# A change to a kernel

A Trainium2 kernel in Tile. Each change is traced through the code before it is run; then its result is given, and at the end why.

## The inputs

From the reference program:

~~~python
D_MODEL = 1024
BATCH = 1
SEQ = 256
DEPTH = 2
D_FF = 2816
EPS = 1e-6
FOURIER_GROUPS = 8
FOURIER_GROUP_DIM = 128
FOURIER_WIDTH = FOURIER_GROUPS * FOURIER_GROUP_DIM
DIL_PAIRS = ((128, 1), (512, 4), (2048, 16))
DIL_HEADS_PER_GROUP = 2
DIL_HEAD_DIM = 64
DIL_HEADS = DIL_HEADS_PER_GROUP * len(DIL_PAIRS)
DIL_WIDTH = DIL_HEADS * DIL_HEAD_DIM
DIL_OUT_WIDTH = DIL_HEADS_PER_GROUP * DIL_HEAD_DIM
DIFF_HEADS = 4
DIFF_HEAD_DIM = 64
DIFF_QK_WIDTH = DIFF_HEADS * 2 * DIFF_HEAD_DIM
DIFF_V_DIM = 2 * DIFF_HEAD_DIM
DIFF_V_WIDTH = DIFF_HEADS * DIFF_V_DIM
SUBLN_EPS = 1e-5
Q_BLOCK = 128
IN_WIDTH = FOURIER_WIDTH + 3 * DIL_WIDTH + 2 * DIFF_QK_WIDTH + DIFF_V_WIDTH
N_BRANCHES = 3
NUM_BUCKETS = 32
MAX_DISTANCE = 1024
N_BIAS_HEADS = DIL_HEADS + DIFF_HEADS
NEG_INF = -1e30
DEPTH_2 = 1
MOBA_HEADS = 8
MOBA_HEAD_DIM = 128
MOBA_WIDTH = MOBA_HEADS * MOBA_HEAD_DIM
MOBA_BLOCK = 256
MOBA_TOPK = 3
MOBA_QCHUNK = 32
ROPE_DIM = MOBA_HEAD_DIM // 4
ROPE_THETA = 500000.0
def setup_inputs(seed=0):
    out = dict(first_inputs(seed))
    for name, value in second_inputs(seed + 1).items():
        if name != "x":
            out[name + "_2"] = value
    return out
def setup_inputs(seed=0):
    import zlib
    import numpy as np
    out = dict(_drawn_inputs(seed))
    spreads = {}
    factors = {}
    for name, (base, spread) in spreads.items():
        noise = np.random.default_rng([zlib.crc32(name.encode()), seed]).standard_normal(out[name].shape)
        drawn = base * np.exp(spread * noise) if base else spread * noise
        out[name] = jnp.asarray(drawn.astype(out[name].dtype))
    for name, factor in factors.items():
        out[name] = (out[name] * factor).astype(out[name].dtype)
    return out
~~~

## The kernel

This version passes the check below. Parts that the changes do not touch are left out, as marked.

~~~python
import math
import numpy as np
import concourse.bacc as bacc
import concourse.bass as bass
import concourse.tile as tile
from concourse import mybir
from concourse.bass_utils import run_bass_kernel_spmd
FT = mybir.dt.float32
FR = mybir.dt.float32r
I32 = mybir.dt.int32
AF = mybir.ActivationFunctionType
OP = mybir.AluOpType
AX = mybir.AxisListType
PSUM = bass.MemoryType.PSUM
S, D, L = 256, 1024, 2
DFF = 2816
# ... lines 17 to 22 stand in the diff
    return [(w, k, c0, c1) for k in range(lo, hi)]
def first_interleaved(w, blocks):
    return [ks(w, 4 * h, 4 * h + 4, a, b) for h in range(2) for a, b in blocks]
def ffn_chunks(g, u, d):
    out = []
    for j in range(6):
        a, b = 512 * j, min(512 * j + 512, DFF)
        if j == 0:
            out += [ks(w, 4 * h, 4 * h + 4, a, b) for h in range(2) for w in (g, u)]
        elif j < 5:
            out += [ks(w, 4 * h, 4 * h + 4, a, b) for w in (g, u) for h in range(2)]
        else:
# ... lines 35 to 43 left out
def mixer_chunks(l):
# ... lines 45 to 51 left out
    out.append([(b, 0, 0, 512), (b, 0, 512, 1024)])
# ... lines 53 to 55 left out
def second_chunks():
# ... lines 57 to 61 left out
    out.append(ks(w, 0, 8, 6144, 6272))
# ... lines 63 to 77 left out
def constants():
    f = np.float32
    c = {}
    c["ident"] = np.eye(128, dtype=f)
# ... lines 82 to 119 left out
    c["fold"] = np.concatenate([np.eye(64, dtype=f)] * 2)
    c["before"] = (s < t).astype(f)
    c["slots"] = np.ascontiguousarray(np.broadcast_to(np.arange(SL, dtype=f), (128, SL)))
# ... lines 123 to 126 left out
def layout(a):
    o = {}
    parts = []
    for ch in dense_chunks():
        rows = [a[w][l][128 * k:128 * k + 128, c0:c1] for (w, l), k, c0, c1 in ch]
        parts.append(np.concatenate(rows, 1).ravel())
    o["dense"] = np.concatenate(parts)
    o["ada"] = np.ascontiguousarray(a["w_ada_2"][0].reshape(8, 128, 6, 1024).transpose(2, 0, 1, 3))
# ... lines 135 to 142 left out
    o["exp_bias_out"] = np.ascontiguousarray(a["b_exp_out_2"][0])
    o["x"] = np.ascontiguousarray(a["x"][0].reshape(2, 128, D).transpose(1, 0, 2))
# ... lines 145 to 158 left out
    o["router"] = np.ascontiguousarray(a["w_router_2"][0].reshape(8, 128, NE).transpose(1, 0, 2))
    o["b_router"] = np.ascontiguousarray(a["b_router_2"][0])
    o["final_norm"] = np.ascontiguousarray(a["final_norm_w_2"])
    o.update(constants())
    return {"d_" + k: v for k, v in o.items()}
def build(tc, I, out, tap=None, stop=None, start=None):
    nc = tc.nc
    I = {k[2:]: v for k, v in I.items()}
    V, A, T, G, SP = nc.vector, nc.scalar, nc.tensor, nc.gpsimd, nc.sync
# ... lines 168 to 176 left out
    def bcast_row(ap, n, off=0):
        return bass.AP(tensor=ap.tensor, offset=ap.offset + off, ap=[[0, 128], [1, n]])
    def rep(ap, n, axis):
        dims = [list(d) for d in ap.ap]
        dims.insert(axis, [0, n])
        return bass.AP(tensor=ap.tensor, offset=ap.offset, ap=dims)
    opened = {}
    def enter(name, bufs, **kw):
        p = pool(name, bufs, **kw)
        opened[name] = p
        return p.__enter__()
    def leave(*names):
        for n in names:
            opened.pop(n).__exit__(None, None, None)
    con = enter("con", 1)
# ... lines 192 to 195 left out
    x = con.tile([128, 2, D], FT, name="x")
    for t in range(2):
        SP.dma_start(x[:, t], I["x"][:, t])
    ident = const("ident", I["ident"], [128, 128])
    gains = const("gains", I["gains"], [128, 6, 8])
    ones = con.tile([128, 128], FT, name="ones")
    V.memset(ones, 1.0)
    mhalf = con.tile([128, 8], FT, name="mhalf")
    V.memset(mhalf, -0.5)
    table = tc.dram_tile([10, 512], FT, name="table")
    tables = tc.dram_tile([128, 5120], FT, name="tables")
    poswgt = tc.dram_tile([2, 128, 2, NE], FT, name="poswgt")
    mods = tc.dram_tile([4, D], FT, name="mods")
    class Stream:
        def __init__(self, chunks, raw, hl, names, ahead=2):
            self.ch, self.raw, self.hl = chunks, raw, hl
            self.nraw, self.ahead = names, ahead
# ... lines 213 to 223 stand in the diff
        def convert(self):
            i = self.c
            r, w = self.R.pop(i), self.ch[i][1]
            h = self.hl.tile([128, 2048], FR, name="wh")
            lo = self.hl.tile([128, 2048], FR, name="wl")
            A.activation(h[:, :w], r[:, :w], AF.Copy)
            V.tensor_tensor(lo[:, :w], r[:, :w], h[:, :w], OP.subtract)
# ... lines 231 to 242 stand in the diff
            return self.C.pop(self.u - 1)
    def split(hi, lo, src, scale=None):
        if scale is None:
            A.activation(hi, src, AF.Copy)
            V.tensor_tensor(lo, src, hi, OP.subtract)
        else:
            A.activation(hi, src, AF.Copy, scale=scale)
            V.scalar_tensor_tensor(lo, src, scale, hi, op0=OP.mult, op1=OP.subtract)
    def prod(ps, xh, xl, wh, wl, start, stop_):
        T.matmul(ps, lhsT=xh, rhs=wh, start=start, stop=False)
        T.matmul(ps, lhsT=xh, rhs=wl, start=False, stop=False)
        T.matmul(ps, lhsT=xl, rhs=wh, start=False, stop=stop_)
    def mm_tok(ps, X, W, pieces, w, last, mid=None):
        xh, xl = X
        wh, wl = W
        for t in range(2):
            if t == 1 and mid:
                mid()
            for k, o in pieces:
                sl = slice(128 * t, 128 * t + 128)
                prod(ps[t][:, :w], xh[:, k, sl], xl[:, k, sl], wh[:, o:o + w], wl[:, o:o + w],
                     k == 0, k == last)
    def rms_power(o, ss, scale, eps):
        V.tensor_scalar(o, ss, scale, eps, op0=OP.mult, op1=OP.add)
        n = o.shape[-1]
        G.tensor_tensor(o, o, mhalf[:, :n], op=OP.pow)
    try:
        dense = []
        off = 0
        for ch in dense_chunks():
            w = width(ch)
            dense.append((bass.AP(tensor=I["dense"].tensor, offset=I["dense"].offset + off, ap=[[w, 128], [1, w]]), w))
            off += 128 * w
        for e in range(NE + 1):
            for j in range(4):
                if e < NE:
                    dense += [(I["exp_in"][e, j, h], 2048) for h in range(2)]
                if e:
                    dense.append((I["exp_out"][e - 1, j // 2, j % 2], 2048))
        raw = enter("raw", RAW)
# ... lines 283 to 291 stand in the diff
        psT = enter("psT", 2, space=PSUM)
        def bank(name="mm"):
            return psA.tile([128, 512], FT, name=name, tag="mm")
        def tbank(name="tp"):
            return psT.tile([128, 512], FT, name=name, tag="tp")
        def two(tile_, k):
            return tile_[:, k:k + 2].rearrange("p a b -> p (a b)")
        def chunk4(h, w=512):
            return [(4 * h + i, w * i) for i in range(4)]
        ada = {"cols": con.tile([128, 2, 8], FT, name="ada_cols")}
        def side_steps():
# ... lines 303 to 315 left out
            V.tensor_tensor(dm, p[:10, :], dm, OP.add)
# ... lines 317 to 321 left out
            def load(i):
                if i < 96:
                    s, k = divmod(i, 8)
                    tiles[i] = adp.tile([128, 512], FT, name="ada_w")
                    SP.dma_start(tiles[i], I["ada"][s // 2, k][:, 512 * (s % 2):512 * (s % 2) + 512])
            load(0)
            load(1)
            for s in range(12):
                acc = ad1.tile([128, 512], FT, name="ada_acc")
                for k in range(8):
                    w = tiles.pop(8 * s + k)
                    if k == 0:
                        V.tensor_scalar(acc, w, c[:, 0:1], None, op0=OP.mult)
                    else:
                        V.scalar_tensor_tensor(acc, w, c[:, k:k + 1], acc, op0=OP.mult, op1=OP.add)
# ... lines 337 to 339 left out
                if s < 4:
# ... lines 341 to 344 left out
                    V.tensor_tensor(ada["cols"][:, s // 2, sl], p[:, :4], bc[:, s // 2, sl], OP.add)
                else:
# ... lines 347 to 350 left out
                    V.tensor_tensor(row, p[0:1, :], row, OP.add)
                    G.dma_start(mods[s // 2 - 2:s // 2 - 1, sl], row)
                yield
        def new_xt():
            return (xtp.tile([128, 8, S], FR, name="xth"), xtp.tile([128, 8, S], FR, name="xtl"))
        def turned(src, k, n=2):
            p = tbank()
            for i in range(n):
                for t in range(2):
                    T.transpose(p[:, 256 * i + 128 * t:256 * i + 128 * t + 128],
                                src[:, t, 128 * (k + i):128 * (k + i) + 128], ident)
            return p
        def make_xt(X, src, half, gcol=None):
            for k in (4 * half, 4 * half + 2):
                p = turned(src, k)
                if gcol is None:
                    split(two(X[0], k), two(X[1], k), p)
                else:
                    for i in range(2):
                        split(X[0][:, k + i], X[1][:, k + i], p[:, 256 * i:256 * i + 256],
# ... lines 371 to 376 left out
        def rms_of(ss, eps, name="rstd", pre=None):
            r = sm.tile([128, 2], FT, name=name)
            V.tensor_tensor(r, ss[:, 0:2], ss[:, 2:4], OP.add)
            if pre is not None:
                for _ in range(2):
                    V.tensor_tensor(r, r, pre, OP.mult)
            rms_power(r, r, 1.0 / D, eps)
            return r
        class Norm:
            def __init__(self, gcol):
                self.g = gcol
                self.X = new_xt()
                self.ss = sm.tile([128, 4], FT, name="ss")
            def half(self, h):
                make_xt(self.X, x, h, self.g)
# ... lines 392 to 394 left out
        def ffn(norm, next_gain):
            X = norm.X
            with pool("ffn", 1) as fp, pool("ffw", 2) as fw:
                hT = (fp.tile([128, 22, S], FR, name="hth"), fp.tile([128, 22, S], FR, name="htl"))
                pend = None
                def turn(j, w, h):
                    for c in range(0, w // 128, 2):
                        p = turned(h, c)
                        split(two(hT[0], 4 * j + c), two(hT[1], 4 * j + c), p)
                for j in range(6):
# ... lines 405 to 407 left out
                    def silu():
                        for t in range(2):
                            A.activation(s[:, t, :w], pg[t][:, :w], AF.Silu, scale=norm.r[:, t:t + 1])
                    def step(ps, lo, n):
                        mm_tok(ps, X, get(), [(lo + i, w * i) for i in range(n)], w, 7)
                    if j == 0:
                        step(pg, 0, 4)
                        norm.half(1)
                        pu = [bank("u") for _ in range(2)]
                        step(pu, 0, 4)
                        step(pg, 4, 4)
                        silu()
                        step(pu, 4, 4)
                    elif j < 5:
                        step(pg, 0, 4)
                        turn(*pend)
                        step(pg, 4, 4)
                        silu()
                        pu = [bank("u") for _ in range(2)]
                        step(pu, 0, 4)
                        step(pu, 4, 4)
                    else:
                        step(pg, 0, 8)
                        turn(*pend)
                        silu()
                        pu = [bank("u") for _ in range(2)]
                        step(pu, 0, 8)
# ... lines 435 to 441 left out
                for c in range(11):
                    W = get()
                    part = tiles[4 * c:4 * c + 4]
                    for n in range(2):
# ... lines 446 to 451 left out
                        if pcs[-1][0] == 21:
                            sl = slice(512 * n, 512 * n + 512)
                            for t in range(2):
                                V.scalar_tensor_tensor(x[:, t, sl], ps[t], 0.5, x[:, t, sl],
                                                       op0=OP.mult, op1=OP.add)
                    if c == 0:
                        turn(*pend)
# ... lines 459 to 461 left out
        class Steps:
            def __init__(self, units):
                self.units, self.live = list(units), []
            def step(self):
                if self.units:
                    self.live.append(self.units.pop(0))
                for u in list(self.live):
                    if next(u, "end") == "end":
                        self.live.remove(u)
                return bool(self.units or self.live)
        def mixer(l, norm, next_gain):
            X = norm.X
            lam_init = 0.8 - 0.6 * math.exp(-0.3 * l)
            mp = enter("mx", 1)
# ... lines 476 to 485 left out
            sg = mp.tile([128, 1], FT, name="subln")
            G.dma_start(sg, I["subln"][:, l])
            fo = enter("fourier", 1)
            fw = enter("fouw", 2)
# ... lines 490 to 493 left out
            ds_ = (fo.tile([128, 2, 256], FR, name="dsh"), fo.tile([128, 2, 256], FR, name="dsl"))
            dc_ = (fo.tile([128, 256], FR, name="dch"), fo.tile([128, 256], FR, name="dcl"))
            ain = (fo.tile([128, 2, D], FR, name="ah"), fo.tile([128, 2, D], FR, name="al"))
            def after_first():
                norm.half(1)
                dg = sm.tile([128, 2, 128], FT, name="diag")
                for t in range(2):
                    V.tensor_scalar(dg[:, t], ident, norm.r[:, t:t + 1], None, op0=OP.mult)
# ... lines 502 to 544 left out
            for g in range(0, 14, 2):
                W = get()
# ... lines 547 to 566 left out
            zb = enter("zb", 2)
# ... lines 568 to 581 left out
            def dil_unit(s, qt):
# ... lines 583 to 585 left out
                lo = aw.tile([128, 3, 256], FT, name="dlog", tag="lo")
# ... lines 587 to 605 left out
                po = bank("dpv")
# ... lines 607 to 612 left out
            def diff_unit(h, qt):
# ... lines 614 to 619 left out
                lo = aw.tile([128, 2, 256], FT, name="flog", tag="lo")
# ... lines 621 to 641 left out
                po = bank("fpv")
# ... lines 643 to 739 left out
        def second_mixer():
            p2 = enter("p2", 1)
# ... lines 742 to 751 left out
            xg = s0.tile([128, 2, D], FT, name="xg", tag="oa")
            ss = s0.tile([128, 4], FT, name="ssx")
            sg = s0.tile([128, 4], FT, name="ssg")
# ... lines 755 to 764 left out
            X = new_xt()
# ... lines 766 to 803 left out
            def turn():
                if pend:
                    nat, dst, n = pend.pop(0)
                    for c in (0, 2):
                        p = turned(nat, c)
                        A.activation(two(dst, 4 * n + c), p, AF.Copy)
# ... lines 810 to 824 left out
            for dst in (kT, mv):
                for n in range(2):
# ... lines 827 to 833 left out
                    else:
                        for t in range(2):
                            A.activation(mv[:, t, 512 * n:512 * n + 512], ps[t], AF.Copy)
            turn()
            tap("mqT", qT)
            mw = enter("mobaw", 2)
            sc = 128 ** -0.5
            def moba_unit(h):
# ... lines 842 to 845 left out
                V.tensor_tensor(e[:, 0:128], p[:, 0:128], causal, OP.add)
                V.tensor_copy(e[:, 128:256], p[:, 128:256])
                V.tensor_tensor(e[:, 256:384], p[:, 256:384], causal, OP.add)
                f = mw.tile([128, 8], FT, name="mf")
                V.tensor_reduce(f[:, 0:1], e[:, 0:128], axis=AX.X, op=OP.max, negate=True)
                V.tensor_reduce(f[:, 1:2], e[:, 128:384], axis=AX.X, op=OP.max, negate=True)
                V.tensor_scalar(f[:, 0:2], f[:, 0:2], sc, None, op0=OP.mult)
                A.activation(e[:, 0:128], e[:, 0:128], AF.Exp, scale=sc, bias=f[:, 0:1], accum_out=f[:, 2:3])
                A.activation(e[:, 128:384], e[:, 128:384], AF.Exp, scale=sc, bias=f[:, 1:2], accum_out=f[:, 3:4])
# ... lines 855 to 857 left out
                for i in range(3):
                    T.transpose(pt[:, 128 * i:128 * i + 128], e[:, 128 * i:128 * i + 128], ident)
                pT = mw.tile([128, 3, 128], FT, name="mpT")
                A.activation(pT.rearrange("p a b -> p (a b)"), pt[:, :384], AF.Copy)
                yield
                po = bank("mpv")
                hs = slice(128 * h, 128 * h + 128)
                T.matmul(po[:, 0:128], lhsT=pT[:, 0], rhs=mv[:, 0, hs], start=True, stop=True)
                for i in range(2):
                    T.matmul(po[:, 128:256], lhsT=pT[:, 1 + i], rhs=mv[:, i, hs], start=i == 0, stop=i == 1)
                for t in range(2):
                    V.tensor_scalar(oa[:, t, hs], po[:, 128 * t:128 * t + 128], f[:, 4 + t:5 + t], None, op0=OP.mult)
            att = Steps([moba_unit(h) for h in range(8)])
            QK = p2.tile([128, 4, 2, S], FT, name="gqk", tag="r0")
            gv = p2.tile([128, 2, D], FT, name="gv", tag="r1")
            lg = (p2.tile([128, 2, 512], FR, name="lgh"), p2.tile([128, 2, 512], FR, name="lgl"))
            gmask = p2.tile([128, 7, 128], I32, name="gmask")
            G.dma_start(gmask, I["gla_mask"])
            gwt = p2.tile([17, 512], FT, name="gwt")
            G.dma_start(gwt, I["gla_gate"])
            gl = p2.tile([17, S], FT, name="gl")
            V.memset(gl, 1.0)
            for g in range(0, 8, 2):
                W = get()
                p = bank("gqk")
                for i in range(2):
                    for k in range(8):
                        o = 1024 * i + 128 * k
                        prod(p[:, 256 * i:256 * i + 256], W[0][:, o:o + 128], W[1][:, o:o + 128],
                             X[0][:, k], X[1][:, k], k == 0, k == 7)
                att.step()
                hh = g % 4
                A.activation(QK[:, hh:hh + 2, 1 if g < 4 else 0], p.rearrange("p (a b) -> p a b", a=2), AF.Copy,
                             scale=sc if g < 4 else 1.0)
            W = get()
            p = bank("glow")
            for k in range(8):
                prod(p[:, :S], W[0][:, 128 * k:128 * k + 128], W[1][:, 128 * k:128 * k + 128],
                     X[0][:, k], X[1][:, k], k == 0, k == 7)
            V.tensor_copy(gl[0:16], p[0:16, :S])
            att.step()
            lsw = enter("lsw", 1)
            for t in range(2):
# ... lines 901 to 905 left out
                V.scalar_tensor_tensor(ab, mn, 2.0, pz, op0=OP.mult, op1=OP.subtract)
                A.activation(ab, ab, AF.Exp)
                A.activation(ab, ab, AF.Ln, bias=1.0)
                V.tensor_tensor(mn, mn, ab, OP.subtract)
                split(lg[0][:, t], lg[1][:, t], mn, 1.0 / 16)
            leave("lsw")
            for n in range(2):
                ps = [bank("gv") for _ in range(2)]
                for h in range(2):
                    mm_tok(ps, X, get(), chunk4(h), 512, 7)
                    att.step()
                for t in range(2):
                    A.activation(gv[:, t, 512 * n:512 * n + 512], ps[t], AF.Copy)
            while att.step():
                pass
            tap("oa", oa)
            oaT = (p2.tile([128, 8, S], FR, name="oah"), p2.tile([128, 8, S], FR, name="oal"))
            for h in range(2):
                make_xt(oaT, oa, h)
            leave("mobaw", "moban", "moba")
            GP = enter("gla", 1)
            gw = enter("glaw", 2)
            ob = GP.tile([128, 2, D], FT, name="ob")
            gr = GP.tile([128, 2, D], FT, name="gr")
            z = GP.tile([128, 2, 2 * D], FT, name="z2")
            obs = GP.tile([128, 8], FT, name="obs")
            nw = GP.tile([128, 256], FT, name="gnw")
            G.dma_start(nw, bcast_row(I["gla_norm"], 256))
            cross = {}
            def gla_unit(h, t):
# ... lines 936 to 961 left out
                if t == 1:
                    px = tbank()
                    T.matmul(px[:, 0:128], lhsT=cross[h], rhs=E[:, 7], start=True, stop=True)
                    A.activation(Sc[:, 1], px[:, 0:128], AF.Copy)
                V.tensor_tensor(Sc[:, 0], p[0][:, 0:128], ident, OP.mult)
# ... lines 967 to 971 left out
                po = bank("go")
                T.matmul(po[:, :256], lhsT=Sc[:, 0], rhs=gv[:, t, vs], start=True, stop=t == 0)
                if t == 1:
                    T.matmul(po[:, :256], lhsT=Sc[:, 1], rhs=gv[:, 0, vs], start=False, stop=True)
                A.activation(ob[:, t, vs], po[:, :256], AF.Copy)
# ... lines 977 to 979 left out
            zb = enter("zb", 2)
            for j in range(6):
                ps = [bank("z") for _ in range(2)]
                for h in range(2):
                    mm_tok(ps, X, get(), chunk4(h), 512, 7)
                    att.step()
                if j < 2:
                    for t in range(2):
                        A.activation(gr[:, t, 512 * j:512 * j + 512], ps[t], AF.Copy)
                else:
                    bg = zb.tile([128, 512], FT, name="bg")
                    G.dma_start(bg, bcast_row(I["b_merge"], 512, 512 * (j - 2)))
                    for t in range(2):
                        V.tensor_tensor(z[:, t, 512 * j - 1024:512 * j - 512], ps[t], bg, OP.add)
            while att.step():
# ... lines 995 to 1004 left out
            for i in (0, 2, 1, 3):
                A.activation(z[:, :, 512 * i:512 * i + 512], z[:, :, 512 * i:512 * i + 512], AF.Sigmoid)
            obT = (p2.tile([128, 8, S], FR, name="obh", tag="r0"), p2.tile([128, 8, S], FR, name="obl", tag="r1"))
            M = new_xt()
            m = gr
            def gated(ps, i, n, first):
                for t in range(2):
# ... lines 1012 to 1015 left out
                    else:
                        V.tensor_tensor(zz, ps[t], zz, OP.mult)
                        V.tensor_tensor(mm, mm, zz, OP.add)
            g1 = p2.tile([128, D], FT, name="gate1", tag="gex")
            G.dma_start(g1, bcast_row(mods, D))
            for n in range(2):
                for b, src in enumerate((oaT, obT)):
                    ps = [bank("y") for _ in range(2)]
                    for h in range(2):
                        mm_tok(ps, src, get(), chunk4(h), 512, 7)
# ... lines 1026 to 1029 left out
                    gated(ps, 2 * b + n, n, b == 0)
            ps = [[bank("o") for _ in range(2)] for _ in range(2)]
            ss = sm.tile([128, 4], FT, name="ss")
            for h in range(2):
                for n in range(2):
                    mm_tok(ps[n], M, get(), chunk4(h), 512, 7)
                    if h == 0 and n == 0:
                        make_xt(M, m, 1)
                    if h == 1:
                        sl = slice(512 * n, 512 * n + 512)
                        for t in range(2):
                            V.tensor_tensor(z[:, t, sl], ps[n][t], g1[:, sl], OP.mult)
# ... lines 1042 to 1048 stand in the diff
            w2 = enter("ew2", 2)
            slots = ep.tile([128, SL], FT, name="slots")
            G.dma_start(slots, I["slots"])
            before = ep.tile([128, 128], FT, name="before")
            G.dma_start(before, I["before"])
            fold = ep.tile([128, SL], FT, name="fold")
            G.dma_start(fold, I["fold"])
            ebias = ep.tile([128, NE, 16], FT, name="ebias")
            G.dma_start(ebias, I["exp_bias"])
            h2 = (ep.tile([128, 2, D], FR, name="h2h"), ep.tile([128, 2, D], FR, name="h2l"))
# ... lines 1059 to 1071 stand in the diff
            B2 = rp.tile([128, D], FT, name="B2")
# ... lines 1073 to 1078 stand in the diff
            G.dma_start(br, bcast_row(I["b_router"], NE))
            V.scalar_tensor_tensor(A2, A2, 1.0, n2, op0=OP.add, op1=OP.mult)
            hn = rp.tile([128, 2, D], FT, name="hn")
            hT = rp.tile([128, 8, S], FT, name="h2T")
            for t in range(2):
                V.scalar_tensor_tensor(hn[:, t], x[:, t], r[:, t:t + 1], A2, op0=OP.mult, op1=OP.mult)
                V.tensor_tensor(hn[:, t], hn[:, t], B2, OP.add)
            for k in range(0, 8, 2):
                p = turned(hn, k)
                A.activation(two(hT, k), p, AF.Copy)
            for t in range(2):
                split(h2[0][:, t], h2[1][:, t], hn[:, t])
            lgt = rp.tile([128, 2, NE], FT, name="lgt")
# ... lines 1092 to 1096 left out
            V.tensor_tensor(lgt, p[:, :2 * NE].rearrange("p (a b) -> p a b", a=2), rep(br, 2, 1), OP.add)
            sel = rp.tile([128, 2, NE], FT, name="sel")
            m8 = rp.tile([128, 2, 8], FT, name="m8")
            nm = rp.tile([128, 2], FT, name="nm")
            den = rp.tile([128, 4], FT, name="den")
# ... lines 1102 to 1111 left out
            V.tensor_reduce(den[:, 0:2], wgt, axis=AX.X, op=OP.add)
            V.reciprocal(den[:, 2:4], den[:, 0:2])
            V.tensor_tensor(wgt, wgt, rep(den[:, 2:4], NE, 2), OP.mult)
# ... lines 1115 to 1119 left out
            T.matmul(p[:, 2 * NE:3 * NE], lhsT=ones, rhs=sel[:, 1], start=False, stop=True)
            V.scalar_tensor_tensor(pos, p[:, :2 * NE].rearrange("p (a b) -> p a b", a=2), 1.0, sel,
                                   op0=OP.add, op1=OP.mult)
            V.tensor_scalar(pos, pos, -1.0, None, op0=OP.add)
            V.tensor_reduce(den[0:1, 0:1], p[0:1, 2 * NE:3 * NE], axis=AX.X, op=OP.max)
            V.tensor_copy(most[:, 0:1], den[0:1, 0:1])
            p = tbank()
            for t in range(2):
                T.transpose(p[:NE, 128 * t:128 * t + 128], wgt[:, t], ident)
            V.tensor_copy(wT.rearrange("p a b -> p (a b)"), p[:NE, :256])
            tap("logits", lgt)
            tap("wgt", wgt)
# ... lines 1132 to 1138 stand in the diff
            pfp = enter("psF", 1, space=PSUM)
            def hbank(name):
                return php.tile([128, 512], FT, name=name, tag="h")
            y = [[ypp.tile([128, 512], FT, name=f"y{t}{n}") for n in range(2)] for t in range(2)]
# ... lines 1143 to 1149 stand in the diff
                    self.oh = w2.tile([128, 2, 256], FR, name="oh")
                    self.x = xgp.tile([128, 8, 4, 2, SL], FR, name="xgt")
                    self.w = w2.tile([128, 4, 2, 128], FT, name="ohw")
                    self.todo = [lambda k=k: self.gather(k) for k in range(8)] + \
                                [lambda e=e: self.weights(e) for e in (0, 2)]
                    for t in range(2):
                        V.tensor_tensor(self.oh[:, t].rearrange("p (a b) -> p a b", a=4),
                                        rep(pos[:, t, 4 * g:4 * g + 4], SL, 2), rep(slots, 4, 1), OP.is_equal)
                def gather(self, k):
                    p = hbank("gat")
                    for i in range(2):
# ... lines 1161 to 1253 stand in the diff
                    sl = slice(512 * n, 512 * n + 512)
                    V.tensor_tensor(ys[:, t, sl], y[t][n], g2[:, sl], OP.mult)
            leave("psF", "psO", "psH", "psY")
            fp = enter("rest", 2)
            f1 = enter("rest1", 1)
            pp = enter("psR", 2, space=PSUM)
            with tc.If(count > SL):
                with tc.For_i(0, NE, 1) as e:
                    rest(e, fp, f1, pp, h2, slots, ys, g2)
            leave("psR", "rest1", "rest")
            return ys, fn
        def rest(e, fp, f1, pp, h2, slots, ys, g2):
# ... lines 1266 to 1278 left out
            for b in range(1, S // SL):
                ohf = f1.tile([128, 2, SL], FT, name="rohf")
                oh = f1.tile([128, 2, SL], FR, name="roh")
                pt = bk("rt")
                for t in range(2):
                    V.tensor_scalar(ohf[:, t], slots, float(SL * b), pw[:, 0, t:t + 1], op0=OP.add, op1=OP.is_equal)
                    V.tensor_copy(oh[:, t], ohf[:, t])
                    V.tensor_scalar(ohf[:, t], ohf[:, t], pw[:, 1, t:t + 1], None, op0=OP.mult)
                    T.transpose(pt[:SL, 128 * t:128 * t + 128], ohf[:, t], ident)
                wt = f1.tile([SL, 2, 128], FT, name="rwt")
                V.tensor_copy(wt.rearrange("p a b -> p (a b)"), pt[:SL, :256])
                xg = f1.tile([128, 8, SL], FT, name="rxg")
                for k in range(8):
                    p = bk("rx")
                    for i in range(2):
                        for t in range(2):
                            T.matmul(p[:, :SL], lhsT=h2[i][:, t, 128 * k:128 * k + 128], rhs=oh[:, t],
                                     start=i + t == 0, stop=i + t == 2)
                    V.tensor_copy(xg[:, k], p[:, :SL])
                ac = f1.tile([128, 8, SL], FT, name="rac")
                hs = f1.tile([SL, 2, 512], FT, name="rhs")
                for j in range(4):
                    p = bk("rh")
                    for h in range(2):
                        w = weights(I["exp_in"][one, j, h])
                        for i in range(4):
                            k = 4 * h + i
                            T.matmul(p[:SL, :], lhsT=xg[:, k], rhs=w[:, 512 * i:512 * i + 512], start=k == 0, stop=k == 7)
                    V.tensor_copy(hs[:, j % 2], p[:SL, :])
                    if j % 2 == 0:
                        continue
                    hf = j // 2
                    pf = bk("rf")
                    for jj in range(2):
                        for c in range(4):
                            o = 4 * (c // 2) + 2 * jj + c % 2
                            T.transpose(pf[:, SL * o:SL * o + SL], hs[:, jj, 128 * c:128 * c + 128], ident[:SL, :SL])
                    v = f1.tile([128, 8, SL], FT, name="rv")
                    V.tensor_tensor(v, pf.rearrange("p (a b) -> p a b", a=8), rep(eb[:, 8 * hf:8 * hf + 8], SL, 2), OP.add)
                    V.tensor_scalar(v, v, 7.0, None, op0=OP.min)
                    sg = f1.tile([128, 4, SL], FT, name="rsg")
                    A.activation(sg, v[:, 0:4], AF.Sigmoid, scale=1.702)
                    V.tensor_scalar(v[:, 4:8], v[:, 4:8], -7.0, 1.0, op0=OP.max, op1=OP.add)
                    V.tensor_tensor(v[:, 4:8], v[:, 4:8], v[:, 0:4], OP.mult)
                    V.tensor_tensor(ac[:, 4 * hf:4 * hf + 4], v[:, 4:8], sg, OP.mult)
                for n in range(2):
                    p = bk("ro")
                    for h in range(2):
                        w = weights(I["exp_out"][one, n, h])
                        for i in range(4):
                            k = 4 * h + i
                            T.matmul(p[:SL, :], lhsT=ac[:, k], rhs=w[:, 512 * i:512 * i + 512], start=k == 0, stop=k == 7)
                    os_ = f1.tile([SL, 512], FT, name="ros")
                    V.tensor_copy(os_, p[:SL, :])
                    sl = slice(512 * n, 512 * n + 512)
                    for t in range(2):
# ... lines 1335 to 1337 left out
                        V.tensor_tensor(d, p, g2[:, sl], OP.mult)
                        V.tensor_tensor(ys[:, t, sl], ys[:, t, sl], d, OP.add)
        def finish(ys, fn):
            ss = sm.tile([128, 4], FT, name="ss")
            for t in range(2):
                V.tensor_tensor(x[:, t], x[:, t], ys[:, t], OP.add)
            for n in range(2):
                sumsq(ss, x, n)
            r = rms_of(ss, 1e-5)
            for t in range(2):
                V.scalar_tensor_tensor(ys[:, t], x[:, t], r[:, t:t + 1], fn, op0=OP.mult, op1=OP.mult)
                SP.dma_start(out[:, t], ys[:, t])
        with tc.manual_schedule():
          try:
              if start == "moe":
                  st.d = st.c = st.u = SECOND
# ... lines 1354 to 1360 stand in the diff
                  r = rms_of(ss, 1e-5)
                  ys, fn = moe(r)
                  finish(ys, fn)
                  raise Stop
              if start == "second":
                  st.d = st.c = st.u = SECOND
                  st.skip = SECOND
                  for _ in side_steps():
                      pass
                  leave("ada1", "ada")
                  r = second_mixer()
                  tap("x2b", x)
                  at("x2b")
                  ys, fn = moe(r)
                  finish(ys, fn)
# ... lines 1376 to 1378 left out
              st.hook = lambda: next(side, None)
# ... lines 1380 to 1392 left out
              leave("ada1", "ada")
# ... lines 1394 to 1396 left out
              ys, fn = moe(r)
              finish(ys, fn)
# ... lines 1399 to 1402 left out
    for n in reversed(list(opened)):
        leave(n)
def kernel(**inputs):
    arrays = layout({k: np.asarray(v) for k, v in inputs.items()})
    nc = bacc.Bacc("TRN2", target_bir_lowering=False, num_devices=1)
    I = {k: nc.dram_tensor(k, v.shape, mybir.dt.from_np(v.dtype), kind="ExternalInput").ap() for k, v in arrays.items()}
    out = nc.dram_tensor("out", (128, 2, D), FT, kind="ExternalOutput").ap()
# ... lines 1410 to 1412 left out
    return np.ascontiguousarray(r.results[0]["out"].transpose(1, 0, 2)).reshape(1, S, D)
~~~

## The check

Each version is built for the chip and then run in the instruction-level simulator with its race detector on. The run must end, and the outputs must be finite and agree with the reference within bounds. A version can fail by a data race, a semaphore race, a deadlock, NaN or inf, wrong values, a read of memory that it has not written, or a refusal by the build. The simulator fills memory that was never written with NaN and refuses most reads of bytes that still belong to an earlier tile. Tile gives a tile its slot at its first write; tiles of one tag take their slots in the order in which the code first writes them, while other ready work may be reordered; a deadlock over slots is found when the kernel is built.

## Change 1, to the kernel above

~~~diff
--- before.py
+++ after.py
@@ -17,6 +17,7 @@
 NE, SL = 32, 64
 NEG = -1e30
 RAW = 2
+MORE = 4
 SECOND = 0
 GLA_LEVELS = [1, 2, 4, 8, 16, 32, 64]
 def ks(w, lo, hi, c0, c1):
@@ -213,11 +214,16 @@
             self.d = self.c = self.u = 0
             self.R, self.C = {}, {}
             self.hook = None
+            self.more = None
+            self.pre, self.post, self.step = [], [], 0
             self.skip = 0
         def load(self):
             if self.d < len(self.ch):
                 ap, w = self.ch[self.d]
-                r = self.raw.tile([128, 2048], FT, name="raw")
+                p = self.raw
+                if self.more:
+                    p = self.more[self.d % (len(self.more))]
+                r = p.tile([128, 2048], FT, name="raw")
                 SP.dma_start(r[:, :w], ap)
                 self.R[self.d] = r
                 self.d += 1
@@ -231,12 +237,22 @@
             self.C[i] = (h, lo)
             self.c += 1
             self.load()
+        def due(self, q):
+            now = [f for n, f in q if n <= self.step]
+            q[:] = [(n, f) for n, f in q if n > self.step]
+            for f in now:
+                f()
+        def later(self, q, n, f):
+            q.append((self.step + n, f))
         def get(self):
             if self.u == self.skip:
                 while self.d < min(self.skip + self.nraw, len(self.ch)):
                     self.load()
+            self.step += 1
+            self.due(self.pre)
             while self.c <= min(self.u + self.ahead, len(self.ch) - 1):
                 self.convert()
+            self.due(self.post)
             if self.hook:
                 self.hook()
             self.u += 1
@@ -283,9 +299,9 @@
         hl = enter("hl", 3)
         st = Stream(dense, raw, hl, RAW)
         get = st.get
-        xtp = enter("xt", 1)
         sm = enter("small", 2)
         jk = enter("junk", 1)
+        xtp = enter("xt", 1)
         adp = enter("ada", 2)
         ad1 = enter("ada1", 1)
         psA = enter("psA", 6, space=PSUM)
@@ -1042,7 +1058,7 @@
                             V.tensor_tensor(x[:, t, sl], x[:, t, sl], z[:, t, sl], OP.add)
                         sumsq(ss, x, n)
             r = rms_of(ss, 1e-5)
-            leave("zb", "glaw", "gla", "p2")
+            leave("zb", "glaw", "gla", "p2", "xt")
             return r
         def moe(r):
             ep = enter("ep", 1)
@@ -1059,13 +1075,9 @@
             wgt = ep.tile([128, 2, NE], FT, name="wgt")
             pos = ep.tile([128, 2, NE], FT, name="pos")
             wT = ep.tile([NE, 2, 128], FT, name="wgtT")
-            bo = ep.tile([NE, D], FT, name="bo")
-            G.dma_start(bo, I["exp_bias_out"])
             most = ep.tile([1, 2], I32, name="most")
-            g2 = ep.tile([128, D], FT, name="gate2")
-            G.dma_start(g2, bcast_row(mods, D, 3 * D))
-            fn = ep.tile([128, D], FT, name="fnorm")
-            G.dma_start(fn, bcast_row(I["final_norm"], D))
+            raw2 = enter("raw2", MORE)
+            st.more = [raw2] * MORE + [raw] * RAW
             rp = enter("router", 1)
             A2 = rp.tile([128, D], FT, name="A2")
             G.dma_start(A2, bcast_row(mods, D, 2 * D))
@@ -1073,6 +1085,8 @@
             G.dma_start(B2, bcast_row(mods, D, D))
             n2 = rp.tile([128, D], FT, name="n2")
             G.dma_start(n2, bcast_row(I["norm2"], D))
+            bo = rp.tile([NE, D], FT, name="bo")
+            G.dma_start(bo, I["exp_bias_out"])
             wr = rp.tile([128, 8, NE], FT, name="wr")
             G.dma_start(wr, I["router"])
             br = rp.tile([128, NE], FT, name="br")
@@ -1132,7 +1146,7 @@
             tap("pos", pos)
             G.dma_start(poswgt[0], pos)
             G.dma_start(poswgt[1], wgt)
-            leave("router", "psT", "psA")
+            leave("psT", "psA")
             ypp = enter("psY", 1, space=PSUM)
             php = enter("psH", 2, space=PSUM)
             pop = enter("psO", 1, space=PSUM)
@@ -1143,7 +1157,9 @@
             for t in range(2):
                 for n in range(2):
                     T.matmul(y[t][n], lhsT=wT[:, t], rhs=bo[:, 512 * n:512 * n + 512], start=True, stop=False)
+            leave("router")
             xgp = enter("xg", 2)
+            PRE, POST, later = st.pre, st.post, st.later
             class Group:
                 def __init__(self, g):
                     self.g = g
@@ -1161,93 +1177,120 @@
                         for t in range(2):
                             T.matmul(p[:, 256 * i:256 * i + 256], lhsT=h2[i][:, t, 128 * k:128 * k + 128],
                                      rhs=self.oh[:, t], start=t == 0, stop=t == 1)
-                    A.activation(self.x[:, k].rearrange("p e c s -> p c e s"),
-                                 p.rearrange("p (c e s) -> p c e s", c=2, e=4), AF.Copy)
+                    later(PRE, 1, lambda: A.activation(self.x[:, k].rearrange("p e c s -> p c e s"),
+                                                       p.rearrange("p (c e s) -> p c e s", c=2, e=4), AF.Copy))
                 def weights(self, e):
-                    p = hbank("wts")
+                    ds_ = []
                     for t in range(2):
                         d = w2.tile([128, 2, 2, SL], FT, name="wdup")
                         oh = self.oh[:, t].rearrange("p (a b) -> p a b", a=4)[:, e:e + 2]
                         wg = rep(wgt[:, t, 4 * self.g + e:4 * self.g + e + 2], SL, 2)
                         for c in range(2):
                             V.tensor_tensor(d[:, :, c], oh, wg, OP.mult)
-                        for i in range(2):
-                            T.transpose(p[:, 256 * i + 128 * t:256 * i + 128 * t + 128],
-                                        d[:, i].rearrange("p a b -> p (a b)"), ident)
-                    V.tensor_copy(self.w[:, e:e + 2].rearrange("p a b c -> p (a b c)"), p)
+                        ds_.append(d)
+                    def turn():
+                        p = hbank("wts")
+                        for t in range(2):
+                            for i in range(2):
+                                T.transpose(p[:, 256 * i + 128 * t:256 * i + 128 * t + 128],
+                                            ds_[t][:, i].rearrange("p a b -> p (a b)"), ident)
+                        later(PRE, 1, lambda: A.activation(self.w[:, e:e + 2].rearrange("p a b c -> p (a b c)"), p,
+                                                           AF.Copy))
+                    later(POST, 1, turn)
                 def step(self):
                     if self.todo:
                         self.todo.pop(0)()
+            def flush():
+                while PRE or POST:
+                    st.step += 1
+                    st.due(PRE)
+                    st.due(POST)
             G0 = Group(0)
             while G0.todo:
                 G0.step()
+                if len(G0.todo) % 2 == 0:
+                    flush()
             grp = {0: G0}
             act, osb = {}, {}
             def combine(e, n):
                 g = grp[e // 4]
                 for t in range(2):
-                    T.matmul(y[t][n], lhsT=g.w[:, e % 4, t], rhs=osb[e][:, n], start=False, stop=e == NE - 1)
+                    T.matmul(y[t][n], lhsT=g.w[:, e % 4, t], rhs=osb[e, n], start=False, stop=e == NE - 1)
+            def hidden(e, j):
+                X = grp[e // 4].x
+                ph = hbank("hid")
+                for h in range(2):
+                    wh, wl = get()
+                    for i in range(4):
+                        k = 4 * h + i
+                        lhs = X[:, k, e % 4].rearrange("p c s -> p (c s)")
+                        T.matmul(ph, lhsT=lhs, rhs=wh[:, 512 * i:512 * i + 512], start=k == 0, stop=False)
+                        T.matmul(ph, lhsT=lhs, rhs=wl[:, 512 * i:512 * i + 512], start=False, stop=k == 7)
+                hs = w2.tile([128, 512], FT, name="hs")
+                later(PRE, 1, lambda: A.activation(hs, ph, AF.Copy))
+                later(POST, 2, lambda: folded(e, j, hs))
+            pfs = {}
+            def folded(e, j, hs):
+                if j % 2 == 0:
+                    pfs[0] = pfp.tile([128, 8, SL], FT, name="pf")
+                pf = pfs[0]
+                for c in range(4):
+                    T.matmul(pf[:, 4 * (c // 2) + 2 * (j % 2) + c % 2], lhsT=hs[:, 128 * c:128 * c + 128], rhs=fold,
+                             start=True, stop=True)
+                if j % 2 == 0:
+                    return
+                hf = j // 2
+                v = w2.tile([128, 8, SL], FT, name="v")
+                V.tensor_tensor(v, pf, rep(ebias[:, e, 8 * hf:8 * hf + 8], SL, 2), OP.add)
+                V.tensor_scalar(v, v, 7.0, None, op0=OP.min)
+                V.tensor_scalar(v[:, 4:8], v[:, 4:8], -7.0, 1.0, op0=OP.max, op1=OP.add)
+                V.tensor_tensor(v[:, 4:8], v[:, 4:8], v[:, 0:4], OP.mult)
+                sg = w2.tile([128, 4, SL], FT, name="sg")
+                hi, lo = (act[e][:, 4 * hf:4 * hf + 4, i] for i in range(2))
+                later(PRE, 1, lambda: A.activation(sg, v[:, 0:4], AF.Sigmoid, scale=1.702))
+                later(POST, 1, lambda: V.tensor_tensor(v[:, 4:8], v[:, 4:8], sg, OP.mult))
+                later(PRE, 2, lambda: A.activation(hi, v[:, 4:8], AF.Copy))
+                later(POST, 2, lambda: V.tensor_tensor(lo, v[:, 4:8], hi, OP.subtract))
+            pos_ = {}
+            def outputs(e, j):
+                n, kh = divmod(j, 2)
+                if kh == 0:
+                    pos_[0] = pop.tile([128, 512], FT, name="po")
+                po = pos_[0]
+                wh, wl = get()
+                for i in range(4):
+                    lhs = act[e][:, 4 * kh + i].rearrange("p c s -> p (c s)")
+                    T.matmul(po, lhsT=lhs, rhs=wh[:, 512 * i:512 * i + 512], start=kh + i == 0, stop=False)
+                    T.matmul(po, lhsT=lhs, rhs=wl[:, 512 * i:512 * i + 512], start=False, stop=kh == 1 and i == 3)
+                if kh:
+                    osb[e, n] = w2.tile([128, 512], FT, name="osb")
+                    later(PRE, 1, lambda: A.activation(osb[e, n], po, AF.Copy))
+                    later(POST, 2, lambda: combine(e, n))
             for e in range(NE + 1):
                 if e == 3:
                     count = nc.values_load(most[:, 0:1], min_val=0, max_val=S,
                                            skip_runtime_bounds_check_because="a count of at most S tokens")
-                if e < NE:
+                if e == NE:
+                    flush()
+                else:
                     act[e] = w2.tile([128, 8, 2, SL], FR, name="act")
                 for j in range(4):
                     if e < NE:
-                        X = grp[e // 4].x
-                        ph = hbank("hid")
-                        for h in range(2):
-                            wh, wl = get()
-                            for i in range(4):
-                                k = 4 * h + i
-                                lhs = X[:, k, e % 4].rearrange("p c s -> p (c s)")
-                                T.matmul(ph, lhsT=lhs, rhs=wh[:, 512 * i:512 * i + 512], start=k == 0, stop=False)
-                                T.matmul(ph, lhsT=lhs, rhs=wl[:, 512 * i:512 * i + 512], start=False, stop=k == 7)
-                        hs = w2.tile([128, 512], FT, name="hs")
-                        A.activation(hs, ph, AF.Copy)
+                        hidden(e, j)
                     if e:
-                        n, kh = divmod(j, 2)
-                        if j == 0:
-                            osb[e - 1] = w2.tile([128, 2, 512], FT, name="osb")
-                        if kh == 0:
-                            po = pop.tile([128, 512], FT, name="po")
-                        wh, wl = get()
-                        for i in range(4):
-                            lhs = act[e - 1][:, 4 * kh + i].rearrange("p c s -> p (c s)")
-                            T.matmul(po, lhsT=lhs, rhs=wh[:, 512 * i:512 * i + 512], start=kh + i == 0, stop=False)
-                            T.matmul(po, lhsT=lhs, rhs=wl[:, 512 * i:512 * i + 512], start=False, stop=kh == 1 and i == 3)
-                        if kh:
-                            A.activation(osb[e - 1][:, n], po, AF.Copy)
-                    if e < NE:
-                        if j % 2 == 0:
-                            pf = pfp.tile([128, 8, SL], FT, name="pf")
-                        for c in range(4):
-                            T.matmul(pf[:, 4 * (c // 2) + 2 * (j % 2) + c % 2], lhsT=hs[:, 128 * c:128 * c + 128], rhs=fold,
-                                     start=True, stop=True)
-                        if j % 2:
-                            hf = j // 2
-                            v = w2.tile([128, 8, SL], FT, name="v")
-                            V.tensor_tensor(v, pf, rep(ebias[:, e, 8 * hf:8 * hf + 8], SL, 2), OP.add)
-                            V.tensor_scalar(v, v, 7.0, None, op0=OP.min)
-                            sg = w2.tile([128, 4, SL], FT, name="sg")
-                            A.activation(sg, v[:, 0:4], AF.Sigmoid, scale=1.702)
-                            V.tensor_scalar(v[:, 4:8], v[:, 4:8], -7.0, 1.0, op0=OP.max, op1=OP.add)
-                            V.tensor_tensor(v[:, 4:8], v[:, 4:8], v[:, 0:4], OP.mult)
-                            V.tensor_tensor(v[:, 4:8], v[:, 4:8], sg, OP.mult)
-                            split(act[e][:, 4 * hf:4 * hf + 4, 0], act[e][:, 4 * hf:4 * hf + 4, 1], v[:, 4:8])
-                    if e and j == 3:
-                        combine(e - 1, 0)
-                    if e > 1 and j == 0:
-                        combine(e - 2, 1)
-                    if e < NE and e % 4 >= 1:
-                        if e % 4 == 1 and j == 0 and e // 4 + 1 < NE // 4:
-                            grp[e // 4 + 1] = Group(e // 4 + 1)
-                        if e // 4 + 1 in grp:
-                            grp[e // 4 + 1].step()
-            combine(NE - 1, 1)
-            leave("xg")
+                        outputs(e - 1, j)
+                    g = e // 4 + 1
+                    if e < NE and e % 4 >= 1 and g < NE // 4:
+                        if e % 4 == 1 and j == 0:
+                            grp[g] = Group(g)
+                        grp[g].step()
+            flush()
+            leave("xg", "raw2", "ew2")
             yp = enter("yout", 1)
+            g2 = yp.tile([128, D], FT, name="gate2")
+            G.dma_start(g2, bcast_row(mods, D, 3 * D))
+            fn = yp.tile([128, D], FT, name="fnorm")
+            G.dma_start(fn, bcast_row(I["final_norm"], D))
             ys = yp.tile([128, 2, D], FT, name="ys")
             for n in range(2):
                 for t in range(2):
@@ -1354,7 +1397,7 @@
                   st.skip = SECOND
                   for _ in side_steps():
                       pass
-                  leave("ada1", "ada")
+                  leave("ada1", "ada", "xt")
                   ss = sm.tile([128, 4], FT, name="ss")
                   for n in range(2):
                       sumsq(ss, x, n)
~~~

### Trace

1. Hunks, in diff order.
   - The constant `MORE = 4` is added.
   - `Stream` gains `more`, the queues `pre` and `post`, the counter `step`, and `due` and `later`. `load` picks its pool by `self.d % len(self.more)`.
   - `xtp` is now entered after `junk` and left at the end of `second_mixer`, or in the "moe" start path.
   - In `moe`, `bo` moves from `ep` to `rp`, and `g2` and `fn` move to `yp`. Pool `raw2` (4 slots of 8 KiB) is added.
   - `router` closes after the `y` matmuls.
   - `gather` and `weights` defer their evacuations and transposes. `Group(0)` is filled with a `flush` at every even `todo` length.
   - The expert loop becomes `hidden`, `folded`, `outputs` and `combine` with delays.
   - `osb` becomes [128, 512] per (e, n).
   - `leave("xg", "raw2", "ew2")` closes the loop.

2. Stream. Does the pool switch overrun a slot? `convert` calls `self.load()` once, and `get` preloads only at `self.u == self.skip`, so `nraw` = 2 raw tiles are outstanding. With six entries in `more`, d % 6 in 0..3 takes `raw2` and 4..5 takes `raw`. No slot is wanted while an unconverted tile holds it. No load follows the last chunk, so leaving `raw2` is safe.

3. Queues. `q[:] = [...]` runs before `f()`, so an entry appended by `f` survives, and the aliases `PRE` and `POST` stay valid. Each lambda captures the locals of its own function call. No late-binding fault appears.

4. Pool order in SBUF is junk, xt, then (ada gone) p2. `leave("zb", "glaw", "gla", "p2", "xt")` goes top down. In `moe` it is ep, ew2, raw2, router, then xg in router's place, and the final leave is xg, raw2, ew2. PSUM pools interleave with these, as they already do with `leave("ada1", "ada")` under open psA and psT. `bo` is read by the y matmuls before `leave("router")`. `g2` and `fn` are loaded by DMA before `V.tensor_tensor(ys..., g2...)`.

5. Space. During the expert loop the changes are +32 KiB (raw2), -16 (xt), -12 (bo, g2, fn) and -4 (osb halves, two slots): net 0. During the router phase `rp` holds A2, B2, n2, bo (16 KiB), hn and hT (16), wr (1) and small tiles, about 34 KiB, against the 32 KiB of xg. That is about 2 KiB above the old loop peak. The contents of `con`, `junk` and `small` are partly left out, so the total cannot be formed.

6. PSUM banks: psY 4, psH 2, psO 1, psF 1, total 8, unchanged.

7. Steady trip, e in 1..31, with B the step before it. `hidden(e, j)` uses gets B+3j+1 and B+3j+2, and `outputs(e-1, j)` uses B+3j+3. `hs` is evacuated in PRE at B+3j+3, and `folded` runs in POST at B+3j+4.
   - j=1: fold B+7, sigmoid and product B+8, hi and lo B+9.
   - j=3: fold B+13, hi and lo B+15, which is step 3 of the next expert.
   - `outputs(e, 0)` at step 3 of the next expert reads k 0..3, written long before. `outputs(e, 1)` at step 6 reads k 4..7, written at step 3. Each read follows its write.

8. e=0 has two gets per j. `folded(0, 3)` is at step 10 and lo at 12; `outputs(0, 0)` is at 11 and `outputs(0, 1)` at 14. At e=32, `flush()` precedes all outputs. The po of n=0 is evacuated in PRE of the get at j=2, before the new po is written. The final flush carries the last `combine`.

9. Slots of tag "h" in the loop. `gather` at step s is evacuated in PRE s+1 before new ph matmuls. `turn` in POST s+1 writes "wts" before ph's first matmul, giving two live banks; "wts" is evacuated in PRE s+2. Two slots suffice. pf is read at B+7 and rewritten at B+10. act, v, sg, hs and osb each keep at most two live.

10. Group timing. A group gets 12 `step()` calls at e%4 = 1..3 for 10 entries. Weights run at e%4 = 3, j = 0 and 1, with the second pair of `wdup` written at B+6 after the transposes at B+4. This closes for groups 1 to 7.

11. Group 0 has no gets between its steps. `todo` starts at 10. Flushes happen at lengths 8, 6, 4, 2, 0, so gathers go two at a time through two "h" slots. Then `weights(0)` leaves length 1, which is odd, so no flush. Its two `wdup` tiles are written by VectorE, and `later(POST, 1, turn)` only queues the readers.

12. Next `weights(2)` runs at once: `d = w2.tile([128, 2, 2, SL], FT, name="wdup")` twice more, each written by `V.tensor_tensor(d[:, :, c], oh, wg, OP.mult)`. `w2 = enter("ew2", 2)` gives that tag 2 slots. The third `wdup` needs the slot of the first, whose only readers are the transposes in `turn`, emitted later by `flush()`. Four tiles are live in issue order against two slots. The old code emitted the transposes directly after each tile's products.

13. Could another engine free the slot? Looking only at the queues, TensorE's first `turn` needs `wdup` 1 and 2 and a free "h" bank, not `wdup` 3, so a scheduler allowed to bring the transposes forward would escape. But the body is under `with tc.manual_schedule():`, where the written order is presumably what is kept. Slot allocation at the first write of the third tile then waits for a release that depends on a later instruction. How strictly that mode holds order is not printed.

14. Remaining places. `y[t][n]` has one start at the bo matmul and accumulates in its own bank, which agrees with the Trainium skill's PSUM page on one group per bank. The new ScalarE reads of PSUM into SBUF are legal for that engine. `rest` uses no `w2` tile.

15. Weighing. Data flow and values hold in every traced trip. The one place where live tiles exceed slots is Group 0's pair of `weights` calls between flushes, met before the expert loop. A slot deadlock at build is the likeliest result. A pass remains possible if the transposes may be scheduled ahead, and lack of space in the router phase is a smaller risk.

Verdict before the run: it deadlocks (chance of passing: 36 in 100).

### Result

The version passed the check.

## Why change 1 passed

A near version read memory that it had not written, or went out of bounds:

~~~text
RuntimeError: Attempt to read data for sbuf tensor act_19947 (id: 2849) accessed memory that's potentially conflicting with
  - act_19489 (line 1274, 
~~~

From that version to this one:

~~~diff
--- before.py
+++ after.py
@@ -1271,5 +1271,7 @@
                     count = nc.values_load(most[:, 0:1], min_val=0, max_val=S,
                                            skip_runtime_bounds_check_because="a count of at most S tokens")
-                if e < NE:
+                if e == NE:
+                    flush()
+                else:
                     act[e] = w2.tile([128, 8, 2, SL], FR, name="act")
                 for j in range(4):
~~~

The delay queues could most easily have broken at the end of the expert loop. For expert 31, let B be the step count when its trip begins. `hidden(31, 3)` makes gets B+10 and B+11, and `outputs(30, 3)` makes get B+12, where `hs` is evacuated. `folded(31, 3)` is due in POST of B+13, and the `hi` and `lo` writes of the second half of `act` at B+15.

In a middle trip, the outputs that read k 4..7 begin at B+18, after those writes. At `e == NE` no `hidden` calls separate the outputs, so `outputs(31, 1)` would run at B+14, before either write is issued. The lines `if e == NE:` and `flush()` drain both queues first.

The near version lacks that flush. Its message names a read of one `act` tile whose bytes conflict with another `act` tile. The pair is likely expert 31's second half and expert 29's tile in the same one of two slots.

The deciding rule comes from the code: a deferred write exists only once `due` calls it, so Tile sees any earlier-issued read of those bytes as a read without that writer. The message confirms it.

On a chip. No chip run of this version is shown, and a pass in the simulator leaves that open.

The trace in hindsight. Steps 13 and 15 went wrong. Steps 11 and 12 counted four `wdup` tiles against two slots, which is correct; steps 13 and 15 made a likely deadlock of it. A shortage is a deadlock only if there is a cycle. The third tile's write waits on VectorE for the transposes of the first `turn`. Those, on TensorE, read only the first pair through `ds_` and need a "wts" bank, which the preceding `flush()` has freed. They need no later VectorE work. Step 13 found this, then assumed that `manual_schedule` makes one engine's wait hold back another engine's later instructions; engines have separate streams, as the Trainium skill's architecture page says. The pass shows that this build accepted it.

Step 8 did place `flush()` before the last outputs, but treated it as a passing remark. Continuing step 7's count without it gives a read at B+14 against a write at B+15, the real edge of the change. The step and slot counts of steps 7 to 10 otherwise hold.

To carry over. When writes are deferred by a count of calls, recount at the trip where some of those calls drop out and check that the deferred writes, or a drain that issues them, precede the first reader. Before calling a slot shortage a deadlock, show that the releasing reads themselves wait on the blocked write.
